# A change to a kernel

A Trainium2 kernel in raw Bass. Each change is traced through the code before it is run; then its result is given, and at the end why.

## The inputs

From the reference program:

~~~python
D_MODEL = 2048
BATCH = 1
SEQ = 512
DEPTH = 1
D_PLE = 256
RMS_EPS = 1e-6
POOL_WINDOWS = (2, 4, 8, 16)
N_POOL_GROUPS = 4
POOL_GROUP_DIM = 128
D_POOL = N_POOL_GROUPS * POOL_GROUP_DIM
N_HEADS = 12
QK_NOPE_DIM = 128
QK_ROPE_DIM = 64
QK_HEAD_DIM = QK_NOPE_DIM + QK_ROPE_DIM
V_HEAD_DIM = 128
Q_LORA_RANK = 512
KV_LORA_RANK = 512
D_ATTN = N_HEADS * V_HEAD_DIM
ROPE_THETA = 10000.0
Q_BLOCK = 128
D_MIX = D_POOL + D_ATTN
D_IN = D_POOL + Q_LORA_RANK + KV_LORA_RANK + QK_ROPE_DIM
PEER_HEADS = 8
PEER_N_KEYS = 128
PEER_N_EXPERTS = PEER_N_KEYS * PEER_N_KEYS
PEER_TOPK = 16
PEER_HALF_DIM = 128
PEER_QUERY_DIM = 2 * PEER_HALF_DIM
PEER_TOKEN_CHUNK = 128
PEER_V_SCALE = 0.5
kernel_name = "hymba_pool_mla_peer_block"
_drawn_inputs = setup_inputs
def setup_inputs(seed: int = 0) -> dict:
    key = jax.random.key(seed)
    ks = jax.random.split(key, 24)
    f32 = jnp.float32
    nrm = lambda k, shape, sc: jax.random.normal(k, shape, f32) * sc
    gain = lambda k, shape: 1.0 + 0.02 * jax.random.normal(k, shape, f32)
    L = DEPTH
    return {
        "x": jax.random.normal(ks[0], (BATCH, SEQ, D_MODEL), f32),
        "p": jax.random.normal(ks[1], (DEPTH, BATCH, SEQ, D_PLE), f32),
        "positions": jnp.broadcast_to(jnp.arange(SEQ, dtype=jnp.int32), (BATCH, SEQ)),
        "mix_norm_g": gain(ks[2], (L, D_MODEL)),
        "w_in": nrm(ks[3], (L, D_MODEL, D_IN), D_MODEL ** -0.5),
        "pool_w": nrm(ks[4], (L, N_POOL_GROUPS, POOL_GROUP_DIM, POOL_GROUP_DIM), POOL_GROUP_DIM ** -0.5),
        "pool_scale": gain(ks[5], (L, D_POOL)),
        "q_norm_g": gain(ks[6], (L, Q_LORA_RANK)),
        "w_uq": nrm(ks[7], (L, Q_LORA_RANK, N_HEADS * QK_HEAD_DIM), Q_LORA_RANK ** -0.5),
        "kv_norm_g": gain(ks[8], (L, KV_LORA_RANK)),
        "w_ukv": nrm(ks[9], (L, KV_LORA_RANK, N_HEADS * (QK_NOPE_DIM + V_HEAD_DIM)), KV_LORA_RANK ** -0.5),
        "w_o": nrm(ks[10], (L, D_MIX, D_MODEL), D_MIX ** -0.5),
        "ffn_norm_g": gain(ks[11], (L, D_MODEL)),
        "peer_wq": nrm(ks[12], (L, D_MODEL, PEER_HEADS * PEER_QUERY_DIM), D_MODEL ** -0.5),
        "peer_sub_keys": nrm(ks[13], (L, PEER_HEADS, 2, PEER_N_KEYS, PEER_HALF_DIM), PEER_HALF_DIM ** -0.5),
        "peer_u": nrm(ks[14], (L, PEER_N_EXPERTS, D_MODEL), D_MODEL ** -0.5),
        "peer_v": nrm(ks[15], (L, PEER_N_EXPERTS, D_MODEL), PEER_V_SCALE),
        "ple_norm_g": gain(ks[16], (L, D_MODEL)),
        "ple_w_gate": nrm(ks[17], (L, D_MODEL, D_MODEL), D_MODEL ** -0.5),
        "ple_w_proj": nrm(ks[18], (L, D_PLE, D_MODEL), D_PLE ** -0.5),
        "final_norm_g": gain(ks[19], (D_MODEL,)),
    }
def setup_inputs(seed=0):
    import zlib
    import numpy as np
    out = dict(_drawn_inputs(seed))
    spreads = {}
    factors = {'pool_scale': 18.488,
     'q_norm_g': 5.738,
     'kv_norm_g': 4.477,
     'ple_norm_g': 64.0,
     'final_norm_g': 8.472,
     'ffn_norm_g': 5.907}
    for name, (base, spread) in spreads.items():
        noise = np.random.default_rng([zlib.crc32(name.encode()), seed]).standard_normal(out[name].shape)
        drawn = base * np.exp(spread * noise) if base else spread * noise
        out[name] = __import__('jax').numpy.asarray(drawn.astype(out[name].dtype))
    for name, factor in factors.items():
        out[name] = (out[name] * factor).astype(out[name].dtype)
    return out
~~~

## The kernel

This version passes the check below. Parts that the changes do not touch are left out, as marked.

~~~python
from contextlib import ExitStack
import concourse.bass as bass
import numpy as np
from concourse import mybir
F32 = mybir.dt.float32
F32R = mybir.dt.float32r
BF16 = mybir.dt.bfloat16
U32 = mybir.dt.uint32
I32 = mybir.dt.int32
ALU = mybir.AluOpType
ACT = mybir.ActivationFunctionType
AX = mybir.AxisListType
P = 128
T = 512
# ... lines 15 to 17 left out
EPS = 1e-6
HEADS = 12
LC = 512 // P
QK = 192
SCALE = QK ** -0.5
WINDOWS = (2, 4, 8, 16)
PH = 8
TOPK = 16
NK = 128
HK = PH * TOPK
TD = 352
TCD = TD // P + 1
TK = 32
D_PLE = 256
U_IN = 0
N_IN = 13
U_HEAD0 = U_IN + N_IN
HEAD_HALF = 6
U_V = U_HEAD0 + 1
N_V = HEADS // 4
U_HEAD = U_V + N_V - 1
U_WO = U_HEAD + HEADS
U_WQ = U_WO + DC
GROUP = 4
N_GROUPS = NK // GROUP
U_ALONE = U_WQ + 2 * PH + 2 * (PH - 1)
ALONE = 12
U_BLOCK = U_ALONE + ALONE
PAIRS = 4
PLAIN = ALONE - PAIRS
U_PEER = U_WQ + 2 * PH + N_GROUPS
# ... lines 49 to 55 stand in the diff
C_GAIN = 512
G_MIX, G_FFN, G_PLE, G_FIN, G_Q, G_KV, G_POOL = (C_GAIN + o for o in (0, 16, 32, 48, 64, 68, 72))
N_GAIN = 76
TB = 32
N_TB = TD // TB
PUT_TB = P // TB
ONE_TB = N_TB - PUT_TB
OH = 8
N_OH = ONE_TB * TB // OH
RUN = 4
ROWS = HK
EARLY = 16
PER_G = 10
ROWS_B = TK
ALL_ROWS = ROWS + ROWS_B
G_DOT = (ALL_ROWS - EARLY) // PER_G
def build_block(nc, x_t, p_t, positions, gains, consts, rope_cols, pool_inv, w_in, pool_w, w_head, w_v,
                w_o, w_q, keys, u_t, u_rows, v_t, v, w_proj, w_gate, out_t):
    ctx = ExitStack()
    with ctx:
        base = (nc.sbuf_base + 63) // 64 * 64
        h_dram = nc.dram_tensor("spilled_scores", (N_GROUPS, P, TD), F32, kind="Internal").ap()
        g_dram = nc.dram_tensor("gate_matrix", (N_TB, P, NK, TB), F32, kind="Internal").ap()
        def at(name, offset, shape, dtype=F32):
            return nc.alloc_sbuf_tensor_at(name, shape, dtype, offset=base + offset)
        K = 1024
        raw_whole = at("raw_whole", 0, [P, 16, P])
        raw = [raw_whole[:, 8 * s:8 * s + 8, :] for s in range(2)]
        w_hi = [at(f"w_hi{s}", (8 + 8 * s) * K, [P, 16, P], F32R) for s in range(2)]
        w_lo = [at(f"w_lo{s}", (24 + 8 * s) * K, [P, 16, P], F32R) for s in range(2)]
        h_at, one, two, rest = 40 * K, 72 * K, 136 * K, 200 * K
# ... lines 87 to 92 left out
        w_hi.append(x2_hi[:, :, TD:TD + P])
        w_lo.append(x2_lo[:, :, TD:TD + P])
        ident = at("ident", rest, [P, P])
        iota = at("iota", rest + 512, [P, P])
        ones = at("ones", rest + K, [P, P])
        ident_b = at("ident_b", rest + K + 512, [P, P], BF16)
        mask_b = at("mask_b", rest + K + 768, [P, P], BF16)
        gain = at("gain", rest + 2 * K, [P, N_GAIN])
        rope_c = at("rope_c", rest + 2 * K + 320, [P, 3])
        p_inv = at("p_inv", rest + 2 * K + 352, [P, 4, 16])
        neg_max = at("neg_max", rest + 2 * K + 640, [P, TC])
        row_sum = at("row_sum", rest + 2 * K + 672, [P, TC])
        row_inv = at("row_inv", rest + 2 * K + 704, [P, TC])
        rinv = at("rinv", rest + 3 * K, [P, T])
        table = at("table", rest + 5 * K, [P, T])
        acc = table
        x_rows = at("x_rows", rest + 7 * K, [P, D])
        zeros = x_rows
        expert = at("expert", rest + 15 * K, [P, PH, TOPK], U32)
        gate_rows = at("gate_rows", rest + 15 * K + 512, [P, ROWS])
        dots = at("dots", rest + 16 * K, [P, ROWS])
        mix = at("mix", rest + 16 * K + 512, [P, ROWS])
        ident_r = at("ident_r", rest + 17 * K, [P, P], F32R)
        rinv_col = at("rinv_col", rest + 17 * K + 512, [P, 4])
        stage = [at("stage0", rest + 16 * K, [P, 2, P]), at("stage1", one + 60 * K + 512, [P, 2, P])]
        fold = at("fold", rest + 17 * K + 576, [P, TK])
        expert_c = at("expert_c", rest + 17 * K + 704, [P, PH, TOPK], U32)
        expert_b = at("expert_b", rest + 18 * K + 192, [P, ROWS_B], U32)
        gate_rows_b = at("gate_rows_b", rest + 18 * K + 320, [P, ROWS_B])
        dots_b = at("dots_b", rest + 18 * K + 448, [P, ROWS_B])
        mix_b = at("mix_b", rest + 18 * K + 576, [P, ROWS_B])
# ... lines 124 to 152 left out
        pick = [at(f"pick{i}", one + (26 + 4 * i) * K, [P, TC * TOPK, TOPK]) for i in range(2)]
        picked = [at(f"picked{i}", one + (34 + 4 * i) * K, [P, TC * TOPK, TOPK]) for i in range(2)]
        sel = [at(f"sel{i}", one + (42 + 2 * i) * K, [P, TC, PH, TOPK]) for i in range(3)]
        pair_e = at("pair_e", one + 59 * K, [P, 2, TOPK])
        cell = at("cell", rest + 18 * K + 704, [P, PH, TOPK], U32)
        put_gate = at("put_gate", rest + 19 * K + 192, [P, PH, TOPK])
        t_v = [at(f"t_v{i}", one + 48 * K + 256 * i, [P, TC, TOPK]) for i in range(2)]
        t_i = [at(f"t_i{i}", one + 49 * K + 256 * i, [P, TC, TOPK], U32) for i in range(2)]
        b_v = at("b_v", one + 50 * K, [P, TC, TOPK])
        b_pos = at("b_pos", one + 50 * K + 256, [P, TC, TOPK], U32)
        pos_hl = [at(f"pos_hl{i}", one + 51 * K + 256 * i, [P, TC * TOPK], U32) for i in range(2)]
        b_exp = at("b_exp", one + 52 * K, [P, TC, TOPK])
        b_sum = at("b_sum", one + 52 * K + 256, [P, TC])
        b_inv = at("b_inv", one + 52 * K + 320, [P, TC])
        t_if = [at(f"t_if{i}", one + 53 * K + 256 * i, [P, TC, TOPK]) for i in range(2)]
        hk_ij = at("hk_ij", one, [P, N_OH, 2 * OH, RUN], BF16)
        hk_g = at("hk_g", one + 3584, [P, N_OH, 3 * OH, RUN], BF16)
        hk_gate = at("hk_gate", one + 8960, [P, N_OH * OH])
        one_ij = [at(f"one_ij{i}", one + 9856 + 4 * K * i, [P, 2 * OH, NK // RUN, RUN], BF16) for i in range(2)]
        one_g = [at(f"one_g{i}", one + 9856 + 8 * K + 6 * K * i, [P, 3 * OH, NK // RUN, RUN], BF16) for i in range(2)]
        iota_b = at("iota_b", one + 9856 + 20 * K, [P, NK // RUN, RUN], BF16)
        g_blk = [at(f"g_blk{i}", one + (30 + 16 * i) * K, [P, NK, TB]) for i in range(2)]
        h_out = at("h_out", one + 62 * K, [P, TD])
        H = TD * 4
        a_hi = [at(f"a_hi{i}", one + H * i, [P, TD], F32R) for i in range(5)]
        a_lo = [at(f"a_lo{i}", one + H * (5 + i), [P, TD], F32R) for i in range(5)]
        g_tile = [at(f"g_tile{i}", one + 10 * H + 4 * H * i, [P, N_TB, GROUP, TB]) for i in range(2)]
        h_s = at("h_s", one + 18 * H, [P, TD])
        h_g = at("h_g", one + 19 * H, [P, TD])
        h_a = at("h_a", one + 20 * H, [P, TD])
        h_pre = [at(f"h_pre{i}", one + (21 + i) * H, [P, TD]) for i in range(2)]
# ... lines 184 to 190 stand in the diff
        pt = at("pt", one + 40 * K - 256, [P, 2, T])
        pt_hi = at("pt_hi", one + 44 * K - 256, [P, 2, T], F32R)
        pt_lo = at("pt_lo", one + 48 * K - 256, [P, 2, T], F32R)
        sq_h = [at(f"sq_h{i}", one + (52 + 2 * i) * K - 256, [P, T]) for i in range(2)]
        proj = at("proj", one, [P, DC, T])
        g_pre = at("g_pre", one + 56 * K, [P, T])
        g_sig = at("g_sig", one + 58 * K, [P, T])
        g_mul = at("g_mul", one + 60 * K, [P, T])
        bank = [ctx.enter_context(nc.psum_tensor(f"bank{i}", [P, T], F32)) for i in range(8)]
        def sem(name):
            return ctx.enter_context(nc.semaphore(name))
        raw_loaded = [sem(f"raw_loaded{s}") for s in range(2)]
        raw_ahead = [sem(f"raw_ahead{x}") for x in range(2)]
        hi_ready = sem("hi_ready")
        lo_ready = sem("lo_ready")
        weights_used = sem("weights_used")
        const_in = sem("const_in")
        small_in = sem("small_in")
        x_in = [sem(f"x_in{i}") for i in range(4)]
        consts_done = sem("consts_done")
        x1_hi_ready = sem("x1_hi_ready")
        x1_ready = sem("x1_ready")
        sq_ready = sem("sq_ready")
        x_added = sem("x_added")
        win_step = sem("win_step")
        rope_step = sem("rope_step")
        rope_sin = sem("rope_sin")
        stat_sum, stat_var, stat_std, stat_inv = (sem(f"stat_{n}") for n in ("sum", "var", "std", "inv"))
        in_out = sem("in_out")
        lat_sq = sem("lat_sq")
# ... lines 221 to 260 left out
        spill_stored = sem("spill_stored")
# ... lines 262 to 272 left out
        g_stored = [sem(f"g_stored{i}") for i in range(2)]
# ... lines 274 to 280 left out
        stage_b_ready, stage_b_used = sem("stage_b_ready"), sem("stage_b_used")
# ... lines 282 to 286 left out
        p_in = sem("p_in")
        p_hi, p_ready = sem("p_hi"), sem("p_ready")
        x3_hi_ready, x3_ready, h3_sq = (sem(f"x3_{n}") for n in ("hi", "ready", "sq"))
        proj_done, act_proj_out, dve_proj_out = sem("proj_done"), sem("act_proj_out"), sem("dve_proj_out")
        gate_pre, gate_sig, gate_mul, h_end = (sem(f"gate_{n}") for n in ("pre", "sig", "mul", "end"))
        end_sq = sem("end_sq")
        fin_ready = sem("fin_ready")
        out_stored = sem("out_stored")
        PER_TOPK = 22
        ROPE_STEPS = 11
        ACC = DC + 1
        def a_slot(m, par):
            return m if m or not par else GROUP
        def head_block(j):
            return j if j < HEAD_HALF else j - HEAD_HALF + 8
        def chunk(tensor, n):
            if isinstance(n, int):
                return tensor[:, n, :]
            return tensor[:, bass.ds(n, 1), :].rearrange("p a t -> p (a t)")
        def row_loads(k):
            return k // 2 + 1 if k < EARLY else (k - EARLY) // 4 + 1 + (EARLY // 2 if k % 4 < 2 else 0)
        def a_places(g):
            return (0, 1, 2, 3, 4, 5, 6, 8) if g < 2 else (0, 1, 2, 3, 4, 6, 7, 9)
        def b_places(g):
            return (7, 9, 10, 11) if g < 2 else (5, 8)
        def first_place(g):
            return EARLY + 12 * g if g < 2 else EARLY + 4 + PER_G * g
        def peer_unit(g, k):
            return g * PER_GROUP + U_PEER + 1 + k
        def peer_slot(k, par):
            return (U_PEER + 1 + k + par) % 2
# ... lines 318 to 324 stand in the diff
        def place(u, slot, rows=False):
            if slot == 0 and (U_SPARE <= u < U_HOME if isinstance(u, int) else rows):
                return 2
            return slot
        def spilled(n):
            return n * GROUP + GROUP - 1
        block = ctx.enter_context(nc.Block())
        @block.sync
        def _(sp):
            def load_unit(u, halves, parts=(0, 1)):
                for s in parts:
                    if not isinstance(u, int) or u > 0:
# ... lines 337 to 345 stand in the diff
            def packed(w, n):
                return lambda s: (raw[s][:, :, :], w[n, :, 8 * s:8 * s + 8, :])
            sp.dma_start(gain[:, :], gains).then_inc(small_in, 16)
            for i in range(4):
                if i < 2:
                    load_unit(0, packed(w_in, 0), parts=(i,))
                sp.dma_start(h[:, 4 * i:4 * i + 4, :], x_t[:, 4 * i:4 * i + 4, :]).then_inc(x_in[i], 16)
            sp.dma_start(ident[:, :], consts[:, C_IDENT:C_IDENT + P]).then_inc(const_in, 16)
            sp.dma_start(iota[:, :], consts[:, C_IOTA:C_IOTA + P]).then_inc(const_in, 16)
            sp.dma_start(mask_f[:, :], consts[:, C_MASK:C_MASK + P]).then_inc(const_in, 16)
            sp.dma_start(dup[:, :], consts[:, C_DUP:C_DUP + P]).then_inc(const_in, 16)
            sp.dma_start(rope_c[:, :], rope_cols).then_inc(const_in, 16)
            sp.dma_start(p_inv[:, :, :], pool_inv).then_inc(const_in, 16)
            sp.dma_start(pool_wt[:, :, :], pool_w).then_inc(const_in, 16)
            sp.dma_start(pos_i[:, :], positions.to_broadcast([P, T])).then_inc(const_in, 16)
            with sp.Fori(1, N_IN) as n:
                load_unit(n, packed(w_in, n))
            def head_w(n):
                return lambda s: (raw[s][:, 0:HEAD_HALF, :], w_head[n, :, HEAD_HALF * s:HEAD_HALF * (s + 1), :])
            load_unit(U_HEAD0, head_w(0))
            for n in range(N_V):
                load_unit(U_V + n, packed(w_v, n))
            load_unit(U_HEAD + 1, head_w(1))
            sp.wait_ge(pool_mixed, 4)
            for i in range(4):
                sp.dma_start(h[:, 4 * i:4 * i + 4, :], x_t[:, 4 * i:4 * i + 4, :]).then_inc(x_again, 16)
            sp.wait_ge(zeros_made, 1)
            for n in range(2, HEADS):
                load_unit(n + U_HEAD, head_w(n))
                if n - 2 < 2 * PUT_TB:
                    b, half = divmod(n - 2, 2)
                    sp.dma_start(g_dram[b, :, 64 * half:64 * half + 64, :],
                                 zeros[:, :].rearrange("p (i t) -> p i t", t=TB)).then_inc(zeros_stored, 16)
            with sp.Fori(0, DC) as n:
                load_unit(n + U_WO, packed(w_o, n))
            load_unit(U_WQ, packed(w_q, 0))
            sp.wait_ge(weights_used, U_WQ)
            sp.dma_start(k_all[:, :, :], keys).then_inc(keys_in, 16)
            load_unit(U_WQ + 1, packed(w_q, 1))
            with sp.Fori(1, PH) as i:
                for k in range(2):
                    load_unit(4 * i + U_WQ - 2 + 2 * k, packed(w_q, 2 * i + k))
                    load_unit(4 * i + U_WQ - 1 + 2 * k, packed(u_t, spilled(2 * i - 2 + k)))
            def load_alone(e):
                load_unit(U_ALONE + e, packed(u_t, spilled(2 * (PH - 1) + e) if U_ALONE + e < U_PEER else U_ALONE + e - U_PEER))
            for e in range(PLAIN + 2):
                load_alone(e)
            def store_block(b, s):
                sp.wait_ge(g_out, (TB // OH) * 2 * (b + 1))
                if b == ONE_TB - 1:
                    sp.dma_start(g_dram[b + PUT_TB, :, 0:TOPK, :], g_blk[s][:, 0:TOPK, :]).then_inc(g_first, 16)
                    sp.dma_start(g_dram[b + PUT_TB, :, TOPK:NK, :], g_blk[s][:, TOPK:NK, :]).then_inc(g_stored[s], 16)
                else:
                    sp.dma_start(g_dram[b + PUT_TB], g_blk[s][:, :, :]).then_inc(g_stored[s], 16)
            for b in range(ONE_TB):
                if b < PAIRS:
                    load_alone(PLAIN + 2 * b + 2)
# ... lines 403 to 414 stand in the diff
                             ).then_inc(g_in[par], 16)
                sp.dma_start(h_pre[par][:, :], h_dram[g]).then_inc(h_in[par], 16)
            def peer_group(g, par, first=False, last=False):
                if not first:
# ... lines 419 to 436 stand in the diff
                peer_group(2 * g2 + 1, 1)
            peer_group(N_GROUPS - 2, 0)
            sp.wait_ge(row_done, 2 * ALL_ROWS)
            sp.dma_start(pt[:, :, :], p_t).then_inc(p_in, 16)
            peer_group(N_GROUPS - 1, 1, last=True)
            for n in range(2):
                load_unit(U_PROJ + n, packed(w_proj, n))
            with sp.Fori(0, DC) as n:
                load_unit(n + U_GATE, packed(w_gate, n))
            for i in range(DC // 2):
                sp.wait_ge(fin_ready, 2 * i + 2)
                sp.dma_start(out_t[:, 2 * i:2 * i + 2, :], proj[:, 2 * i:2 * i + 2, :]).then_inc(out_stored, 16)
            sp.wait_ge(out_stored, 16 * (DC // 2))
        @block.tensor
        def _(pe):
            def passes(out, blk, slot, m_hi, m_lo, first, last):
                pe.matmul(out, w_hi[slot][:, blk, :], m_hi, start=first, stop=False)
                pe.matmul(out, w_hi[slot][:, blk, :], m_lo, start=False, stop=False)
                return pe.matmul(out, w_lo[slot][:, blk, :], m_hi, start=False, stop=last)
            def half_in(u, s):
                pe.wait_ge(lo_ready, 2 * u + 1 + s)
            def unit(u, slot, out, x_hi, x_lo, before=None, quarter_done=None):
                for b in range(16):
                    if b % 8 == 0:
                        half_in(u, b // 8)
                    if before:
                        before(b)
                    mm = passes(out, b, slot, x_hi(b), x_lo(b), b == 0, b == 15)
                    if b == 15:
                        mm.then_inc(weights_used, 1)
                    if quarter_done and b % 4 == 3:
# ... lines 468 to 470 left out
            def dense_x2(tensor):
                return lambda b: tensor[:, b, 0:TD]
# ... lines 473 to 476 left out
            def unit_dense(u, slot, k, **more):
                unit(u, place(u, slot, rows=True), bank[k][:, 0:TD], dense_x2(x2_hi), dense_x2(x2_lo), **more)
# ... lines 479 to 657 left out
            def sparse_rows_b(i):
                pe.wait_ge(stage_b_ready, i + 1)
                if i < 2:
                    pe.wait_ge(g_out, (TB // OH) * 2 * ONE_TB)
                else:
                    pe.wait_ge(rows_out, 4 + i - 1)
                for j in range(4):
                    mm = pe.transpose(bank[6 + i % 2][:, j * P:(j + 1) * P], stage_b[i % 2][:, j, :], ident[:, :])
                mm.then_inc(stage_b_used, 1)
# ... lines 667 to 690 left out
            def g_group(q, s, first=False):
                pe.wait_ge(oh_g, q + 1)
                for half in range(2):
                    out = bank[6 + half]
                    if not first:
# ... lines 696 to 704 left out
            def g_pair(b):
                for j in range(2):
                    def half_done(quarter):
                        if quarter % 2:
                            e = 2 * j + quarter // 2
                            g_group(b * (TB // OH) + e, e % 2, first=b == 0 and e == 0)
# ... lines 711 to 732 left out
            for b in range(PAIRS, ONE_TB - 1):
                g_block(b)
            unit_dense(U_PEER, U_PEER % 2, 0, quarter_done=groups(ONE_TB - 1))
# ... lines 736 to 739 left out
            def second_product(g, par, q, u, slot, first=False):
                if q == 0:
                    pe.wait_ge(e_ready, GROUP * g + GROUP)
                half_in(u, 0)
                half_in(u, 1)
                for c in range(4):
                    if not (first and q == 0):
                        pe.wait_ge(v_added, 16 * g + 4 * q - 3 + c)
                    for m in range(GROUP):
                        a = a_slot(m, par)
                        mm = passes(bank[2 + c][:, 0:TD], 4 * m + c, slot, a_hi[a][:, :], a_lo[a][:, :],
                                    m == 0, m == GROUP - 1)
                    mm.then_inc(v_done if c < 3 else weights_used, 1)
            def peer_group(g, par, first=False, last=False, turn=False):
                for k, scaled in enumerate((g * GROUP, g * GROUP + 1, g * GROUP + 3)[:2 if last else 3]):
                    first_product(peer_unit(g, k), peer_slot(k, par), (1 + k + par) % 2,
                                  scaled=None if first and k == 0 else scaled)
                    if first and k != 1:
# ... lines 758 to 766 left out
                for q in range(4):
                    k = 3 + q - (1 if last else 0)
                    second_product(g, par, q, peer_unit(g, k), place(peer_unit(g, k), peer_slot(k, par), rows=True), first)
            peer_group(0, 0, first=True)
            peer_group(1, 1)
            with pe.Fori(1, N_GROUPS // 2 - 1) as g2:
                peer_group(2 * g2, 0)
                peer_group(2 * g2 + 1, 1)
            peer_group(N_GROUPS - 2, 0, turn=True)
            peer_group(N_GROUPS - 1, 1, last=True)
            pe.wait_ge(p_ready, 2)
            for n in range(DC):
                u, b = U_PROJ + n // 8, n % 8 * 2
                if n % 4 == 0:
                    half_in(u, n // 4 % 2)
                if n >= 8:
                    pe.wait_ge(dve_proj_out if n % 2 else act_proj_out, n // 2 - 3)
                elif 2 <= n < 6:
                    pe.wait_ge(v_added, 16 * N_GROUPS - 5 + n)
                for c in range(2):
                    mm = passes(bank[n % 8][:, :], b + c, u % 2, pt_hi[:, c, :], pt_lo[:, c, :], c == 0, c == 1)
                mm.then_inc(weights_used if n % 8 == 7 else proj_done, 1)
            pe.wait_ge(x3_ready, DC)
            pe.wait_ge(act_proj_out, DC // 4 + 1)
            pe.wait_ge(dve_proj_out, DC // 4 + 1)
            unit_x2(U_GATE, U_GATE % 2, 0)
            pe.wait_ge(dve_proj_out, DC // 2)
            pe.wait_ge(acc_step, 2 * ACC)
            pe.matmul(bank[7][:, :], ones[:, :], acc[:, :], start=True, stop=True).then_inc(stat_sum, 1)
            unit_x2(U_GATE + 1, (U_GATE + 1) % 2, 1)
            with pe.Fori(1, DC // 2) as i:
                for k in range(2):
                    pe.wait_ge(gate_pre, 2 * i + k - 1)
                    unit_x2(2 * i + k + U_GATE, (U_GATE + k) % 2, k)
            pe.wait_ge(acc_step, 3 * ACC)
            pe.matmul(bank[7][:, :], ones[:, :], acc[:, :], start=True, stop=True).then_inc(stat_sum, 1)
        @block.scalar
        def _(act):
            def hi(u, slot, halves=(0, 1), n=8, ahead=0):
                slot = place(u, slot)
                for s in halves:
                    act.wait_ge(raw_loaded[s], 16 * u + (16 - 16 * ahead))
                    if s == 0 and not (isinstance(u, int) and u < 2):
                        act.wait_ge(weights_used, u - 1)
                    act.activation(w_hi[slot][:, 8 * s:8 * s + n, :], raw[s][:, 0:n, :], ACT.Copy)\
# ... lines 812 to 818 stand in the diff
                    act.wait_ge(row_done, 2 * ALL_ROWS)
                x = ahead_buffer(k, par)
                for s in halves:
                    if s == 0:
                        act.wait_ge(raw_ahead[x], ahead_loaded(g, k, par))
                        act.wait_ge(weights_used, u - 1)
                    act.activation(w_hi[slot][:, 8 * s:8 * s + 8, :], raw_two[x][s][:, :, :], ACT.Copy).then_inc(hi_ready, 1)
            def alone():
                act.wait_ge(small_in, 16)
            def std(k, buf):
                act.wait_ge(stat_var, k + 1)
                act.activation(buf[:, :], buf[:, :], ACT.Sqrt).then_inc(stat_std, 1)
            act.wait_ge(small_in, 16)
            for i in range(4):
                if i < 2:
                    hi(0, 0, halves=(i,))
                act.wait_ge(x_in[i], 16)
                for c in range(4 * i, 4 * i + 4):
                    act.activation(x1_hi[:, c, :], h[:, c, :], ACT.Copy, scale=gain[:, c:c + 1])\
                       .then_inc(x1_hi_ready, 1)
            hi(1, 1)
            for c in range(DC):
                if c == 12:
                    hi(2, 0)
                act.activation(sq_x[:, c, :], h[:, c, :], ACT.Square).then_inc(sq_ready, 1)
            hi(3, 1)
            std(0, rinv)
            hi(4, 0)
            hi(5, 1)
            act.wait_ge(rope_step, ROPE_STEPS)
            act.activation(table[:, :], ang[:, :], ACT.Sin).then_inc(rope_sin, 1)
# ... lines 850 to 943 left out
            def spill(n, k, u):
                if not isinstance(n, int) or n >= 1:
                    alone()
                    act.wait_ge(spill_stored, 16 * n)
                act.wait_ge(weights_used, u + 1)
                act.activation(h_out[:, :], bank[4 + k][:, 0:TD], ACT.Copy).then_inc(spill_out, 1)
                act.wait_ge(spill_out, n + 1)
                act.dma_start(h_dram[n], h_out[:, :]).then_inc(spill_stored, 16)
# ... lines 952 to 982 left out
            for e in range(PLAIN):
# ... lines 984 to 998 left out
                if e == 1:
                    act.activation(stage[0][:, 0, :].rearrange("p (q t) -> p q t", t=TK),
                                   rinv[:, TD:TD + TK].unsqueeze(1).to_broadcast([P, 4, TK]), ACT.Copy).then_inc(stage_ready, 1)
                if e == 5:
                    def spread(i):
                        return bank[i][:, P:TD].rearrange("p (q t) -> p q t", t=OH).unsqueeze(3)\
                            .to_broadcast([P, N_OH, OH, RUN])
                    act.wait_ge(hk_turned, 3)
                    act.activation(hk_gate[:, :], bank[2][:, P:TD], ACT.Copy).then_inc(hk_ready, 1)
# ... lines 1008 to 1019 left out
            def rows_stage_b(i):
                if i >= 2:
                    act.wait_ge(stage_b_used, i - 1)
                for j in range(4):
                    c = 4 * i + j
                    ins = act.activation(stage_b[i % 2][:, j, :].rearrange("p (q t) -> p q t", t=TK),
                                         h[:, c, TD:TD + TK].unsqueeze(1).to_broadcast([P, 4, TK]), ACT.Copy,
                                         scale=gain[:, c + G_FFN - C_GAIN:c + G_FFN - C_GAIN + 1])
                ins.then_inc(stage_b_ready, 1)
# ... lines 1029 to 1039 left out
            def g_free(b):
                if b >= 2:
                    act.wait_ge(g_stored[b % 2], 16 * (b // 2))
# ... lines 1043 to 1055 left out
            def g_block(b, last=False):
# ... lines 1057 to 1063 left out
                if not last:
# ... lines 1065 to 1067 left out
            rows_stage_b(0)
            for b in range(PAIRS):
                g_pair(b)
            for b in range(PAIRS, ONE_TB):
                g_block(b, last=b == ONE_TB - 1)
            def rows_evict_b(i):
                act.wait_ge(stage_b_used, i + 1)
                if i == 0:
                    act.wait_ge(g_stored[0], 16 * ((ONE_TB + 1) // 2))
                    act.wait_ge(g_stored[1], 16 * (ONE_TB // 2))
                act.activation(x_rows_b[:, 4 * P * i:4 * P * (i + 1)], bank[6 + i % 2][:, :], ACT.Copy).then_inc(rows_out, 1)
            def gelu(j):
                act.wait_ge(e_scaled, j + 1)
                act.activation(h_g[:, :], h_s[:, :], ACT.Gelu_apprx_tanh).then_inc(e_gelu, 1)
            def gated_hi(j, a):
                act.wait_ge(e_gated, j + 1)
                act.activation(a_hi[a][:, :], h_a[:, :], ACT.Copy).then_inc(e_hi, 1)
            def activate(j, a):
                gelu(j)
                gated_hi(j, a)
            def third_hi(c):
                act.wait_ge(v_added, 16 * (N_GROUPS - 1) + c + 1)
                act.wait_ge(acc_added, 5)
                act.activation(x2_hi[:, c, :], h[:, c, :], ACT.Copy,
                               scale=gain[:, G_PLE - C_GAIN + c:G_PLE - C_GAIN + c + 1]).then_inc(x3_hi_ready, 1)
                if c >= 2:
                    act.wait_ge(acc_step, ACC + c)
                act.activation(sq_h[c % 2][:, :], h[:, c, :], ACT.Square).then_inc(h3_sq, 1)
            def peer_group(g, par, first=False, last=False):
                p = g * GROUP + 1
                def between(k, j, a):
                    hi_peer(g, k, par, halves=(0,), first=first)
                    gelu(j)
                    hi_peer(g, k, par, halves=(1,), first=first)
# ... lines 1102 to 1111 stand in the diff
                    activate(p + 1, a_slot(1, par))
                else:
                    between(1, p, a_slot(3, par))
                    between(2, p + 1, a_slot(1, par))
                if first:
                    rows_evict_b(0)
                    rows_evict_b(1)
                    rows_stage_b(2)
                    rows_stage_b(3)
                if last:
                    activate(p + 2, a_slot(2, par))
                else:
                    between(3, p + 2, a_slot(2, par))
                    between(4, p + 3, a_slot(0, 1 - par))
                    if first:
                        rows_evict_b(2)
                        rows_evict_b(3)
                for q in range(4):
                    if last and q == 3:
                        hi(U_PROJ, U_PROJ % 2, ahead=N_AHEAD)
                    elif last:
                        hi_peer(g, 3 + q, par)
                    elif q and not (first and q == 3):
                        hi_peer(g, 4 + q, par, first=first)
                    elif q:
                        hi_peer(1, 0, 1)
                    if last:
                        for c in range(4 * q, 4 * q + 4):
                            third_hi(c)
            peer_group(0, 0, first=True)
            peer_group(1, 1)
# ... lines 1143 to 1148 left out
            with act.Fori(G_DOT // 2, N_GROUPS // 2 - 1) as g2:
                peer_group(2 * g2, 0)
                peer_group(2 * g2 + 1, 1)
            peer_group(N_GROUPS - 2, 0)
# ... lines 1153 to 1155 left out
            peer_group(N_GROUPS - 1, 1, last=True)
            hi(U_PROJ + 1, (U_PROJ + 1) % 2, ahead=N_AHEAD)
            for n in range(0, DC, 2):
                if n == 8:
                    hi(U_GATE, U_GATE % 2, ahead=N_AHEAD)
                act.wait_ge(proj_done, n + 1 - n // 8)
                act.activation(proj[:, n, :], bank[n % 8][:, :], ACT.Copy).then_inc(act_proj_out, 1)
            hi(U_GATE + 1, (U_GATE + 1) % 2, ahead=N_AHEAD)
            std(4, rinv)
            def gate_out(n, k, more=True):
                if more:
                    hi(n + U_GATE + 1, (U_GATE + 1 + k) % 2, ahead=N_AHEAD)
                act.wait_ge(gate_pre, n + 1)
                act.activation(g_sig[:, :], g_pre[:, :], ACT.Sigmoid).then_inc(gate_sig, 1)
                alone()
                act.wait_ge(h_end, n + 1)
                act.activation(bank[2 + k][:, :], chunk(h, n), ACT.Square).then_inc(end_sq, 1)
            act.wait_ge(gate_pre, 1)
            act.activation(g_sig[:, :], g_pre[:, :], ACT.Sigmoid).then_inc(gate_sig, 1)
            act.wait_ge(h_end, 1)
            act.activation(bank[2][:, :], h[:, 0, :], ACT.Square).then_inc(end_sq, 1)
            with act.Fori(0, (DC - 2) // 2) as i:
                gate_out(2 * i + 1, 1)
                gate_out(2 * i + 2, 0)
            gate_out(DC - 1, 1, more=False)
            std(5, rinv)
        @block.vector
        def _(dve):
            def lo(u, slot, halves=(0, 1), n=8):
                slot = place(u, slot)
                for s in halves:
                    dve.wait_ge(hi_ready, 2 * u + s + 1)
                    dve.tensor_tensor(w_lo[slot][:, 8 * s:8 * s + n, :], raw[s][:, 0:n, :],
                                      w_hi[slot][:, 8 * s:8 * s + n, :].bitcast(F32), ALU.subtract)\
# ... lines 1190 to 1196 stand in the diff
                for s in halves:
                    dve.wait_ge(hi_ready, 2 * u + s + 1)
                    dve.tensor_tensor(w_lo[slot][:, 8 * s:8 * s + 8, :], raw_two[x][s][:, :, :],
                                      w_hi[slot][:, 8 * s:8 * s + 8, :].bitcast(F32), ALU.subtract).then_inc(lo_ready, 1)
            def inverse(k, buf, n):
                dve.wait_ge(stat_sum, k + 1)
                dve.tensor_scalar(buf[:, :], bank[7][:, :], 1.0 / n, EPS, ALU.mult, ALU.add).then_inc(stat_var, 1)
                dve.wait_ge(stat_std, k + 1)
                dve.reciprocal(buf[:, :], buf[:, :]).then_inc(stat_inv, 1)
                dve.wait_ge(stat_inv, k + 1)
            dve.memset(ones[:, :], 1.0).then_inc(consts_done, 1)
            for c in range(DC):
                if c % 4 == 0 and c < 8:
                    lo(0, 0, halves=(c // 4,))
                dve.wait_ge(x1_hi_ready, c + 1)
                dve.scalar_tensor_tensor(x1_lo[:, c, :], h[:, c, :], gain[:, c:c + 1],
                                         x1_hi[:, c, :].bitcast(F32), ALU.mult, ALU.subtract).then_inc(x1_ready, 1)
            lo(1, 1)
            dve.wait_ge(const_in, 16 * 8)
            dve.tensor_copy(ident_b[:, :], ident[:, :]).then_inc(consts_done, 1)
            dve.tensor_copy(mask_b[:, :], mask_f[:, :]).then_inc(consts_done, 1)
            dve.tensor_copy(ident_r[:, :], ident[:, :]).then_inc(consts_done, 1)
            dve.tensor_reduce(fold[:, :], ident[:, :].rearrange("p (q t) -> p t q", t=TK), AX.X, ALU.add)\
               .then_inc(fold_made, 1)
            def add_squares(i):
                dve.wait_ge(sq_ready, 8 * i + 8)
                dve.tensor_reduce(x_acc[i][:, :], sq_x[:, 8 * i:8 * i + 8, :].rearrange("p c t -> p t c"), AX.X, ALU.add)\
                   .then_inc(x_added, 1)
            def in_evict(u, slot):
                dve.wait_ge(weights_used, u + 1)
                dve.tensor_tensor(chunk(z, u), bank[slot][:, :], rinv[:, :], ALU.mult).then_inc(in_out, 1)
# ... lines 1228 to 1280 left out
            dve.tensor_tensor(key_p[:, :], z[:, 8, :], table[:, :], ALU.mult).then_inc(key_turned, 1)
# ... lines 1282 to 1288 left out
            def head_rv(hd):
                dve.wait_ge(r_done, hd + 1)
                dve.scalar_tensor_tensor(q_r[:, :], bank[1][:, :], SCALE, table[:, :], ALU.mult, ALU.mult)\
# ... lines 1292 to 1546 left out
            def scale(j, m, par, n, u=None, b=None):
                if m == GROUP - 1:
# ... lines 1549 to 1553 left out
                dve.tensor_tensor(h_s[:, :], scores[:, 0:TD], rinv[:, 0:TD], ALU.mult).then_inc(e_scaled, 1)
# ... lines 1555 to 1570 left out
            def add_acc_b():
                dve.wait_ge(acc_turned, 5)
                hc = h[:, :, TD:TD + TK]
                dve.tensor_tensor(hc, bank[6][:, :].rearrange("p (c k) -> p c k", k=TK), hc, ALU.add).then_inc(acc_added, 1)
            def peer_group(g, g2, par, first=False, last=False, rows=lambda n: None, turn=False):
                p = g * GROUP + 1
                more = g < 2 if isinstance(g, int) else False
                def lo_half(k, s):
                    if last and k == 6:
                        lo(U_PROJ, U_PROJ % 2, halves=(s,))
                    elif first and k == 7:
                        lo_peer(1, 0, 1, halves=(s,))
                    else:
                        lo_peer(g, k, par, halves=(s,), first=first)
# ... lines 1585 to 1591 left out
                if first:
                    lo_half(1, 0)
                    lo_half(1, 1)
                    dve.wait_ge(g_done, 2 * (TB // OH) * ONE_TB)
                    scale(0, 0, par, g2, U_PEER, 0)
# ... lines 1597 to 1602 left out
                    scale(p + 1, 1, par, g2, peer_unit(g, 0), (1 + par) % 2)
# ... lines 1604 to 1609 left out
                else:
                    chain(p, 3, par, g2, 1, 0)
                    rows(1)
                    chain(p + 1, 1, par, g2, 2, 2, peer_unit(g, 0), (1 + par) % 2)
# ... lines 1614 to 1616 left out
                if last:
                    scale(p + 2, 2, par, g2, peer_unit(g, 1), (2 + par) % 2)
                    gate(p + 2, 2, par, g2)
                    gated_lo(p + 2, 2, par)
                else:
                    chain(p + 2, 2, par, g2, 3, 3, peer_unit(g, 1), (2 + par) % 2)
# ... lines 1623 to 1626 left out
                def add_v(q, c):
                    if c < 3:
                        dve.wait_ge(v_done, 12 * g + 3 * q + c + 1)
                    else:
                        dve.wait_ge(weights_used, peer_unit(g, 3 + q - (1 if last else 0)) + 1)
                    hc = h[:, 4 * q + c, 0:TD]
                    dve.tensor_tensor(hc, bank[2 + c][:, 0:TD], hc, ALU.add).then_inc(v_added, 1)
                for q in range(4):
                    k = 4 + q - (1 if last else 0)
                    chained = q == 0 and not last
                    if chained:
                        scale(p + 3, 0, 1 - par, g2 + par, peer_unit(g, 2), (3 + par) % 2)
# ... lines 1639 to 1659 left out
                    if last:
# ... lines 1661 to 1699 left out
            peer_group(0, 0, 0, first=True, rows=dots_first(0))
# ... lines 1701 to 1716 left out
            with dve.Fori(G_DOT // 2 + 1, N_GROUPS // 2 - 1) as g2:
                peer_group(2 * g2, g2, 0, rows=mixes_of(g2, 0))
                peer_group(2 * g2 + 1, g2, 1, rows=mixes_of(g2, 1))
            peer_group(N_GROUPS - 2, N_GROUPS // 2 - 1, 0, turn=True)
# ... lines 1721 to 1725 left out
            peer_group(N_GROUPS - 1, N_GROUPS // 2 - 1, 1, last=True)
# ... lines 1727 to 1759 left out
        def _(pool):
# ... lines 1761 to 1798 left out
            def load_row(n, index=None, table=None):
# ... lines 1800 to 1808 left out
                if index is None:
                    index, table = expert[:, n // TOPK, n % TOPK:n % TOPK + 1], u_rows
                pool.indirect_dma_start(row[b][:, :], None, table, bass.IndirectOffsetOnAxis(ap=index, axis=0))\
                    .then_inc(row_in[b], 16)
            def load_group(g, a_from, b_from, table, start=0):
                for n in range(start, 12 if g < 2 else 10):
# ... lines 1815 to 1820 left out
                    load_row(first_place(g) + n, index, table)
# ... lines 1822 to 1836 left out
            for s in range(2):
                pool.wait_ge(g_stored[s], 16 * ((ONE_TB + 1 - s) // 2))
# ... lines 1839 to 1842 left out
            for g in range(G_DOT, N_GROUPS - 2):
# ... lines 1844 to 1867 left out
def kernel(x, p, positions, mix_norm_g, w_in, pool_w, pool_scale, q_norm_g, w_uq, kv_norm_g, w_ukv, w_o,
# ... lines 1869 to 1878 left out
    arrays = {
# ... lines 1880 to 1894 left out
        "u_t": a(peer_u)[0].reshape(NK, NK, DC, P).transpose(0, 3, 2, 1),
        "u_rows": a(peer_u)[0],
        "v_t": a(peer_v)[0].reshape(N_GROUPS, GROUP, P, 4, 4 * P).transpose(0, 3, 2, 1, 4).reshape(4 * N_GROUPS, P, 16, P),
# ... lines 1898 to 1909 left out
~~~

## The check

Each version is built for the chip and then run in the instruction-level simulator with its race detector on. The run must end, and the outputs must be finite and agree with the reference within bounds. A version can fail by a data race, a semaphore race, a deadlock, NaN or inf, wrong values, a read of memory that it has not written, or a refusal by the build. The simulator fills memory that was never written with NaN and refuses most reads of bytes that still belong to an earlier tile.

## Change 1, to the kernel above

~~~diff
--- before.py
+++ after.py
@@ -49,7 +49,7 @@
 PER_GROUP = 7
 N_PEER = PER_GROUP * N_GROUPS
 U_PROJ = U_PEER + N_PEER
-U_AHEAD = U_PEER + 1 + PER_GROUP
+U_AHEAD = U_PEER + 4
 N_AHEAD = U_PROJ - U_AHEAD
 U_GATE = U_PROJ + 2
 C_IDENT, C_IOTA, C_MASK, C_DUP = 0, 128, 256, 384
@@ -184,7 +184,7 @@
         row_acc = x_rows
         x_rows_b = at("x_rows_b", one + 32 * K - 256, [P, D])
         row_acc_b = x_rows_b
-        stage_b = [at("stage_b0", rest + 5 * K, [P, 4, P]), at("stage_b1", one + 60 * K, [P, 4, P])]
+        stage_b = [at("stage_b0", rest + 5 * K, [P, 4, P]), at("stage_b1", one + 14 * TD * 4, [P, 4, P])]
         raw_b_whole = at("raw_b_whole", one + 56 * K - 256, [P, 16, P])
         raw_b = [raw_b_whole[:, 8 * s:8 * s + 8, :] for s in range(2)]
         row = [at(f"row{i}", o, [P, D]) for i, o in enumerate((8 * K, 24 * K, one + 40 * K - 256, one + 48 * K - 256))]
@@ -318,7 +318,7 @@
         def ahead_buffer(k, par):
             return (7 * par + k + 1) % 2
         def ahead_loaded(g, k, par):
-            return 56 * g + (8 * (k - ahead_buffer(k, par)) - 40)
+            return 56 * g + 8 * (k - ahead_buffer(k, par))
         raw_two = (raw_b, raw)
         whole_two = (raw_b_whole, raw_whole)
         U_SPARE, U_HOME = U_ALONE + 2, peer_unit(N_GROUPS - 1, 0)
@@ -337,9 +337,7 @@
                         sp.wait_ge(lo_ready, 2 * u - 1 + s)
                     dst, src = halves(s)
                     sp.dma_start(dst, src).then_inc(raw_loaded[s], 16)
-            def load_peer(g, k, par, table, n, first=False):
-                if first:
-                    return load_unit(peer_unit(g, k), packed(table, n))
+            def load_peer(g, k, par, table, n):
                 x = ahead_buffer(k, par)
                 sp.wait_ge(lo_ready, 2 * peer_unit(g, k) - 2)
                 sp.dma_start(whole_two[x][:, :, :], table[n, :, :, :]).then_inc(raw_ahead[x], 16)
@@ -403,12 +401,15 @@
                     load_alone(PLAIN + 2 * b + 3)
                 else:
                     load_alone(ALONE + b + 2)
+                if b == ONE_TB - 1:
+                    sp.wait_ge(g_stored[1], 16 * (ONE_TB // 2))
+                    sp.wait_ge(spill_stored, 16 * N_GROUPS)
+                    sp.dma_start(raw_b_whole[:, :, :], v_t[0, :, :, :]).then_inc(raw_ahead[0], 16)
                 store_block(b, b % 2)
-            for s in range(2):
-                sp.wait_ge(g_stored[s], 16 * (ONE_TB // 2))
+            load_unit(peer_unit(0, 2), packed(u_t, GROUP))
+            sp.wait_ge(g_stored[0], 16 * (ONE_TB // 2))
             sp.wait_ge(g_first, 16)
             sp.wait_ge(gates_put, 16 * TOPK * PH)
-            sp.wait_ge(spill_stored, 16 * N_GROUPS)
             def load_g(g, par):
                 sp.dma_start(g_tile[par][:, :, :, :],
                              g_dram[:, :, bass.ds(g * GROUP, GROUP), :].rearrange("b j i t -> j b i t")
@@ -419,18 +420,17 @@
                     for m in range(1, GROUP - 1):
                         load_peer(g, m - 1, par, u_t, g * GROUP + m)
                 if first:
-                    load_peer(g, 2, par, u_t, (g + 1) * GROUP, first=True)
+                    load_peer(g, 4, par, v_t, g * 4 + 1)
+                    sp.wait_ge(stage_b_used, 4)
                     load_g(g + 1, 1 - par)
                 elif not last:
                     sp.wait_ge(e_gated, GROUP * g)
                     load_g(g + 1, 1 - par)
                     load_peer(g, 2, par, u_t, (g + 1) * GROUP)
-                for q in range(4):
-                    load_peer(g, 3 + q - (1 if last else 0), par, v_t, g * 4 + q, first=first)
+                for q in range(2 if first else 0, 4):
+                    load_peer(g, 3 + q - (1 if last else 0), par, v_t, g * 4 + q)
             load_g(0, 0)
             peer_group(0, 0, first=True)
-            sp.wait_ge(g_stored[0], 16 * ((ONE_TB + 1) // 2))
-            sp.wait_ge(stage_b_used, 4)
             peer_group(1, 1)
             with sp.Fori(1, N_GROUPS // 2 - 1) as g2:
                 peer_group(2 * g2, 0)
@@ -812,7 +812,7 @@
                        .then_inc(hi_ready, 1)
             def hi_peer(g, k, par, halves=(0, 1), first=False):
                 u, slot = peer_unit(g, k), peer_slot(k, par)
-                if first:
+                if first and k < 3:
                     return hi(u, slot, halves)
                 slot = place(u, slot, rows=True)
                 if isinstance(u, int) and U_HOME <= u < U_HOME + 2:
@@ -1102,10 +1102,9 @@
                     gated_hi(j, a)
                 if first:
                     hi_peer(g, 1, par, first=True)
-                    act.wait_ge(g_stored[1], 16 * (ONE_TB // 2))
-                    rows_stage_b(1)
                     act.wait_ge(g_done, 2 * (TB // OH) * ONE_TB)
                     gelu(0)
+                    rows_stage_b(1)
                     gated_hi(0, a_slot(0, par))
                     activate(p, a_slot(3, par))
                     hi_peer(g, 2, par, first=True)
@@ -1190,7 +1189,7 @@
                        .then_inc(lo_ready, 1)
             def lo_peer(g, k, par, halves=(0, 1), first=False):
                 u, slot = peer_unit(g, k), peer_slot(k, par)
-                if first:
+                if first and k < 3:
                     return lo(u, slot, halves)
                 slot = place(u, slot, rows=True)
                 x = ahead_buffer(k, par)
~~~

### Trace

1. The hunks in order.
   - `U_AHEAD` goes from `U_PEER + 1 + PER_GROUP` to `U_PEER + 4`, which also moves `N_AHEAD`.
   - `stage_b[1]` moves from `one + 60K` to `one + 14*TD*4`.
   - `ahead_loaded` loses its `- 40`. It is the wait value for `raw_ahead[x]`.
   - `load_peer` loses its `first` route through `load_unit`.
   - SP loads `v_t[0]` into `raw_b_whole` before the last `store_block`, loads `peer_unit(0, 2)` early, and moves its waits on `g_stored` and `spill_stored`.
   - In `peer_group` on SP, the first group loads k=4 through the ahead route, waits `stage_b_used` 4, then runs q=2,3. Two waits before `peer_group(1, 1)` go.
   - `hi_peer` and `lo_peer` take the old `raw` route only for `first and k < 3`.
   - ACT's `rows_stage_b(1)` moves behind `gelu(0)` and loses its `g_stored[1]` wait.

2. Unit numbers. U_WQ = 44, U_ALONE = 74, U_PEER = 92, and `peer_unit(g, k)` = 7g + 93 + k. Group 0 holds units 93 to 99, group 1 begins at 100, and U_PROJ = 316. U_AHEAD was 100 and is now 96, which is `peer_unit(0, 3)`. N_AHEAD goes from 216 to 220. For U_PROJ, `hi` waits for `raw_loaded` 16*316 + 16 - 16*220 = 1552 = 16*97. The raw route now carries units 0 to 95 (96 loads per half), and U_PROJ is the 97th. That closes: the new constant matches the split at k=3.

3. New place of `stage_b[1]`. Its offset is one + 19712, length 2048, so it ends at 21760. `one_g[0]` spans 18048 to 24192, and `g_tile[1]` begins at 10H + 4H = 19712 with H = 1408. Is `one_g[0]` still being read? ACT runs `act.wait_ge(g_done, 2 * (TB // OH) * ONE_TB)` before `rows_stage_b(1)`, so the gate matmuls are over. Does the load of `g_tile[1]` overwrite the stage? SP has `sp.wait_ge(stage_b_used, 4)` before `load_g(g + 1, 1 - par)`, and each `stage_b_used` comes from the last transpose of its stage. Closed by that wait.

4. Early load into `raw_b_whole`, at one + 56K - 256 to one + 64K - 256. `g_blk[1]` covers one + 46K to one + 62K, and `h_out` covers one + 62K to one + 63.375K. N_TB = 11, PUT_TB = 4, ONE_TB = 7. Slot 1 stores blocks 1, 3, 5, so `g_stored[1]` reaches 48 = 16*(7//2), which the new wait asks for. Block 6 uses slot 0, so nothing writes `g_blk[1]` afterwards. `spill_stored` at 16*N_GROUPS covers `h_out`. The full multiples of 16 mean landed data, as the Trainium skill's DMA page says. `stage1` at one + 60K + 512 is used in lines partly left out; no finding there.

5. Early `load_unit(peer_unit(0, 2), ...)`, unit 95. It waits for `lo_ready` 189 and 190, i.e. the halves of unit 94. Unit 94 is loaded by `load_alone(ALONE + b + 2)` at b=6: e=20, 74 + 20 = 94. Its hi is `hi_peer(g, 1, par, first=True)`, ahead of `gelu(0)`, and its lo is `lo_half(1, 0)` and `lo_half(1, 1)`, ahead of DVE's `g_done` wait. Neither needs the later `load_g(0, 0)` in the printed lines, and the last `store_block` is already issued. No cycle appears here.

6. The move of `rows_stage_b(1)` behind `gelu(0)`. `gelu(0)` needs `e_scaled` 1, from DVE's `scale(0, 0, par, g2, U_PEER, 0)`, which rests on the U_PEER product. PE's call of `sparse_rows_b(1)` is in lines left out, but U_PEER's product is issued before `peer_group(0, 0, first=True)`. No finding.

7. Which ahead buffer holds which unit? `ahead_buffer(k, par)` = (7*par + k + 1) % 2. For par 0, k=3 gives 0, k=4 gives 1, k=5 gives 0, k=6 gives 1. For par 1, k=0 gives 0. Units 96, 97, 98, 99, 100 therefore use buffers 0, 1, 0, 1, 0. With 16 per load, the loads leave `raw_ahead[0]` at 16 (unit 96), 32 (98), 48 (100), and `raw_ahead[1]` at 16 (97), 32 (99).

8. Does `ahead_loaded` give those numbers? The former formula for unit 100 gave 56 + 8*0 - 40 = 16, right when unit 100 was the first ahead load; for unit 102 (k=2) it gave 56 + 16 - 40 = 32, also right. Four further units add two loads, 32, to each buffer, so the matching constant is -40 + 32 = -8. The new formula has 0. Unit 96: 8*(3 - 0) = 24, against 16 after its load. Unit 97: 8*(4 - 1) = 24 against 16. Unit 98: 40 against 32. Unit 100: 56 against 48. A middle unit, g=16, k=0, par 0: buffer 1, 896 - 8 = 888, whereas unit 205 is the 55th load of buffer 1, 880. The excess is 8 throughout. The last group keeps it, since the formula is linear in g.

9. Can the semaphore pass 24 by another route? ACT in `between(3, p + 2, ...)` calls `hi_peer(0, 3, 0, halves=(0,), first=True)`. `first and k < 3` is false, so it reaches `act.wait_ge(raw_ahead[x], ahead_loaded(g, k, par))` with x=0 and value 24. The first increment is the `v_t[0]` load, giving 16. The next printed SP load on `raw_ahead[0]` is `load_peer(0, 5, ...)`, at q=2. The load of k=4 raises `raw_ahead[1]` only. A further increment in left-out lines would have upset the exact counts of the former formula, and the diff adds only the one already counted.

10. Does the k=5 load come anyway? `load_peer` first runs `sp.wait_ge(lo_ready, 2 * peer_unit(g, k) - 2)`, which is 2*98 - 2 = 194. `lo_ready` rises by two per unit, so 194 means units 0 to 96 are complete. Unit 96's lo in `lo_peer` waits for `hi_ready` 2*96 + 1 = 193. That increment belongs to the activation standing behind ACT's wait for 24. So ACT waits for SP's load of 98, SP waits for DVE's lo of 96, and DVE waits for ACT's hi of 96.

11. Is that cycle reached on every schedule? `stage_b_used` 4 comes from stages 2 and 3, which ACT issues before `between(3, ...)`, so SP can reach q=2 and stops there. No branch or ordering avoids ACT's wait, and a DMA adds 16 in total, so a value of 24 cannot be met by one load.

12. Weighing. The moved buffers, the early loads and the new unit split close on printed waits. The wait values of `raw_ahead` do not: each is 8 too high, and on unit 96 the surplus can be met only by a load that itself needs unit 96 finished. The cycle is certain, while no printed line shows an earlier race. The forecast is a stop in group 0 with ACT, SP and DVE waiting on each other.

Verdict before the run: it deadlocks (chance of passing: 3 in 100).

### Result

The version deadlocked.

~~~text
DeadlockException: Deadlock detected!
simulate(): machine quiescent with 6 timeline(s) still parked — deadlock:
  Core 0: DVE waits for ACT, ACT waits for SP, SP waits for DVE.
  The program has branches, so an instruction said to be still to come may never run.
  Core 0: DVE is stuck at I-10389 (TensorTensor, kernel.py:1198): hi_ready (Sem104) is 192 and must be >= 193. ACT I-8440 (Activation, kernel.py:825) would add 1, but comes 1 instruction after I-8439, where ACT is stuck; 115 more instructions would add to it.
  Core 0: ACT is stuck at I-8439 (EventSemaphore, just before kernel.py:825): raw_ahead0 (Sem102) is 16 and must be >= 24. SP I-556 (DMACopy, kernel.py:343) would add 16, but SP is stuck at it; 17 more instructions would add to it.
  Core 0: SP is stuck at I-556 (DMACopy, kernel.py:343): lo_ready (Sem105) is 192 and must be >= 194. DVE I-10389 (TensorTensor, kernel.py:1198) would add 1, but DVE is stuck at it; 143 more instructions would add to it.
  Core 0: PL is stuck at I-13025 (RegisterMove, just before kernel.py:1810): row_done (Sem206) is 20 and must be >= 21. DVE I-10398 (TensorScalarPtr, kernel.py:1485) would add 1, but comes 5 instructions after I-10389, where DVE is stuck; 79 more instructions would add to it.
  Core 0: PE is stuck at I-4836 (EventSemaphore, just before kernel.py:453): e_ready (Sem191) is 3 and must be >= 4. DVE I-10396 (TensorTensor, kernel.py:1563) would add 1, but comes 4 instructions after I-10389, where DVE is stuck; 36 more instructions would add to it.
~~~

## Trying a fix

Steps 8 and 10 found it: `ahead_loaded` is 8 too high. ACT's `raw_ahead0` is 16 and must be >= 24; SP stands at `lo_ready` 194, DVE at `hi_ready` 193. The constant must be -8 for every ahead unit; the new loads and split can stay.

~~~diff
--- before.py
+++ after.py
@@ -319,5 +319,5 @@
             return (7 * par + k + 1) % 2
         def ahead_loaded(g, k, par):
-            return 56 * g + 8 * (k - ahead_buffer(k, par))
+            return 56 * g + 8 * (k - ahead_buffer(k, par)) - 8
         raw_two = (raw_b, raw)
         whole_two = (raw_b_whole, raw_whole)
~~~

Units 96 to 100 now wait for 16, 16, 32, 32 and 48, exactly what their loads give, and unit 205 for 880. Each reload still follows its buffer's previous `lo_ready`. The early `h_pre` loads overlap `g_blk[0]` only in the part that `g_first` covers. A race in left-out lines, hidden behind the stop, remains the main risk; a pass is likely. Chance of passing: 88 in 100.

The patched version passed the check.

The run confirms the cause: with the subtraction the patched version passes the check, though it was not run on a chip. The patch cures the fault, gives up no part of the change and adds no wait. The moved buffers and dropped waits were run only together, so no single one of those hunks is proven necessary or harmless alone.

## Why change 1 failed

A wait on `raw_ahead[x]` has to ask for the total that the load it stands for and the earlier loads on that semaphore add: a smaller value can pass before the data has landed, and a larger one needs a later load. Here each load adds 16 to its buffer's semaphore, and the constant in `ahead_loaded` has to follow `U_AHEAD`. Before the change group 0 took the `raw_loaded` route, and the constant fitted the first ahead unit after it.

The waits are part of the program, so a chip would hang too: the debugging page of the Trainium skill names an unsatisfiable set of semaphore waits as a cause of hangs. That is not run.

The trace in hindsight. The forecast of the trace was right. Steps 8 to 10 decided it, and they hold.

Step 9's claim that no further increment hides in left-out lines was an inference; the value of `raw_ahead0` in the message confirms it. Steps 4 and 6 left doubts about `stage1` and PE's unseen call of `sparse_rows_b(1)`. The failing run did not stop on either, and the patched version keeps those edits and passes the simulator's check. Step 11 relied on unseen calls for `stage_b_used` 4; SP stuck at its k=5 load, which comes after that wait, settles it.

To carry over. When a change moves the first unit that uses a counted semaphore, recompute the wait value for that first unit against the increments up to and including its own load. A surplus smaller than what one load adds can still demand a later load that depends on this very unit.
